# Spreading the per-token expert work of the last 32 tokens over both table passes, with a wider two-column down pass and new homes for the copied token rows

A Trainium2 kernel in raw Bass, reviewed for correctness before it was run.

## The reference

~~~python
import math
import jax
import jax.numpy as jnp
from jax import lax
import numpy as np
D_MODEL = 1024
BATCH = 1
SEQ = 256
DEPTH = 1
MEM_LEN = 256
NSA_HEAD_DIM = 64
NSA_WIDTH = D_MODEL // 2
NSA_HEADS = NSA_WIDTH // NSA_HEAD_DIM
NSA_KV_GROUPS = 2
NSA_Q_PER_KV = NSA_HEADS // NSA_KV_GROUPS
CMP_BLOCK = 32
CMP_STRIDE = 16
CMP_HIDDEN = 2 * NSA_HEAD_DIM
SLC_BLOCK = 64
SLC_TOPN = 16
SLC_QBLOCK = 64
WIN = 512
WIN_QBLOCK = 128
FORCE_SCORE = 1e4
HG_DK = 128
HG_DV = HG_DK
HG_HEADS = (D_MODEL - NSA_WIDTH) // HG_DK
HG_CHUNK = 64
XA_HEADS = 4
XA_HEAD_DIM = D_MODEL // XA_HEADS
PEER_HEADS = 8
PEER_NKEYS = 128
PEER_N_EXPERTS = PEER_NKEYS * PEER_NKEYS
PEER_DKEY = 128
PEER_TOPK = 16
PEER_TOKEN_BLOCK = 128
IN_SPLITS = (NSA_WIDTH,) + (NSA_KV_GROUPS * NSA_HEAD_DIM,) * 6 + (NSA_HEADS * 3,) + (HG_HEADS * HG_DK, HG_HEADS * HG_DK, HG_HEADS * HG_DV, HG_HEADS * HG_DV)
IN_COLS = sum(IN_SPLITS)
LN_EPS = 1e-5
NEG_INF = -1e30
DEEPNORM_ALPHA = (2.0 * DEPTH) ** 0.25
DEEPNORM_BETA = (8.0 * DEPTH) ** -0.25
kernel_name = 'nsa_hgrn2_peer_deepnorm_hybrid'
def _layer_norm(x, g, b):
    xf = x.astype(jnp.float32)
    mu = jnp.mean(xf, axis=-1, keepdims=True)
    var = jnp.mean(jnp.square(xf - mu), axis=-1, keepdims=True)
    y = (xf - mu) * lax.rsqrt(var + LN_EPS)
    return (y * g.astype(jnp.float32) + b.astype(jnp.float32)).astype(x.dtype)
def _masked_softmax(s, mask):
    return jax.nn.softmax(jnp.where(mask, s, NEG_INF), axis=-1)
def _compress(blocks, pos_emb, w1, w2):
    b, nc, l, g, dh = blocks.shape
    h = (blocks + pos_emb[None, None, :, None, :]).transpose(0, 1, 3, 2, 4).reshape(b, nc, g, l * dh)
    return jax.nn.gelu(h @ w1) @ w2
def _nsa(q, k_cmp, v_cmp, k_slc, v_slc, k_win, v_win, gate_logits, cmp_pos, cmp_w1, cmp_w2):
    B, S = q.shape[0], q.shape[1]
    G, R, Dh = NSA_KV_GROUPS, NSA_Q_PER_KV, NSA_HEAD_DIM
    scale = Dh ** -0.5
    qg = q.reshape(B, S, G, R, Dh)
    pos = np.arange(S)
    n_cmp = (S - CMP_BLOCK) // CMP_STRIDE + 1
    cmp_idx = np.arange(n_cmp)[:, None] * CMP_STRIDE + np.arange(CMP_BLOCK)[None, :]
    kc = _compress(k_cmp[:, cmp_idx], cmp_pos[0], cmp_w1[0], cmp_w2[0])
    vc = _compress(v_cmp[:, cmp_idx], cmp_pos[1], cmp_w1[1], cmp_w2[1])
    cmp_valid = cmp_idx[:, -1][None, :] <= pos[:, None]
    s_cmp = jnp.einsum('bsgrd,bngd->bgrsn', qg, kc).astype(jnp.float32) * scale
    p_cmp = _masked_softmax(s_cmp, cmp_valid) * cmp_valid.any(-1)[:, None]
    o_cmp = jnp.einsum('bgrsn,bngd->bsgrd', p_cmp.astype(vc.dtype), vc)
    n_slc = S // SLC_BLOCK
    n_top = min(SLC_TOPN, n_slc)
    slc_start = np.arange(n_slc) * SLC_BLOCK
    cmp_start = np.arange(n_cmp) * CMP_STRIDE
    overlap = ((cmp_start[:, None] < slc_start[None, :] + SLC_BLOCK)
               & (cmp_start[:, None] + CMP_BLOCK > slc_start[None, :])).astype(np.float32)
    imp = jnp.einsum('bgrsn,nj->bsgj', p_cmp, jnp.asarray(overlap))
    cur = pos // SLC_BLOCK
    jb = np.arange(n_slc)
    forced = (jb[None] == 0) | (jb[None] == cur[:, None]) | (jb[None] == cur[:, None] - 1)
    future = jb[None] > cur[:, None]
    sel_score = jnp.where(future[None, :, None, :], -jnp.inf,
                          jnp.where(forced[None, :, None, :], FORCE_SCORE, imp))
    _, sel_idx = lax.top_k(sel_score, n_top)
    ks_b = k_slc.reshape(B, n_slc, SLC_BLOCK, G, Dh).transpose(0, 3, 1, 2, 4)
    vs_b = v_slc.reshape(B, n_slc, SLC_BLOCK, G, Dh).transpose(0, 3, 1, 2, 4)
    nqb = S // SLC_QBLOCK
    q_blocks = qg.reshape(B, nqb, SLC_QBLOCK, G, R, Dh).swapaxes(0, 1)
    i_blocks = sel_idx.reshape(B, nqb, SLC_QBLOCK, G, n_top).swapaxes(0, 1)
    p_blocks = jnp.asarray(pos.reshape(nqb, SLC_QBLOCK))
    b_ix = jnp.arange(B)[:, None, None, None]
    g_ix = jnp.arange(G)[None, None, :, None]
    def slc_block(args):
        qb, ib, pb = args
        kg = ks_b[b_ix, g_ix, ib]
        vg = vs_b[b_ix, g_ix, ib]
        s = jnp.einsum('bqgrd,bqgnld->bqgrnl', qb, kg).astype(jnp.float32) * scale
        key_pos = ib[..., None] * SLC_BLOCK + jnp.arange(SLC_BLOCK)
        ok = (key_pos <= pb[None, :, None, None, None])[:, :, :, None]
        s = jnp.where(ok, s, NEG_INF)
        p = jax.nn.softmax(s.reshape(B, SLC_QBLOCK, G, R, n_top * SLC_BLOCK), axis=-1).reshape(s.shape)
        return jnp.einsum('bqgrnl,bqgnld->bqgrd', p.astype(vg.dtype), vg)
    o_slc = lax.map(slc_block, (q_blocks, i_blocks, p_blocks)).swapaxes(0, 1).reshape(B, S, G, R, Dh)
    nwb = S // WIN_QBLOCK
    band = np.arange(nwb)[:, None] * WIN_QBLOCK + np.arange(WIN + WIN_QBLOCK)[None, :]
    key_pos_w = band - WIN
    q_pos_w = pos.reshape(nwb, WIN_QBLOCK)
    win_ok = ((key_pos_w[:, None, :] <= q_pos_w[:, :, None])
              & (key_pos_w[:, None, :] > q_pos_w[:, :, None] - WIN)
              & (key_pos_w[:, None, :] >= 0))
    pad = ((0, 0), (WIN, 0), (0, 0), (0, 0))
    kband = jnp.pad(k_win, pad)[:, band].swapaxes(0, 1)
    vband = jnp.pad(v_win, pad)[:, band].swapaxes(0, 1)
    qw = qg.reshape(B, nwb, WIN_QBLOCK, G, R, Dh).swapaxes(0, 1)
    def win_block(args):
        qb, kb, vb, mb = args
        s = jnp.einsum('bqgrd,bkgd->bgrqk', qb, kb).astype(jnp.float32) * scale
        p = _masked_softmax(s, mb[None, None, None])
        return jnp.einsum('bgrqk,bkgd->bqgrd', p.astype(vb.dtype), vb)
    o_win = lax.map(win_block, (qw, kband, vband, jnp.asarray(win_ok))).swapaxes(0, 1).reshape(B, S, G, R, Dh)
    gates = jax.nn.sigmoid(gate_logits.astype(jnp.float32)).reshape(B, S, G, R, 3).astype(q.dtype)
    o = gates[..., 0:1] * o_cmp + gates[..., 1:2] * o_slc + gates[..., 2:3] * o_win
    return o.reshape(B, S, NSA_WIDTH)
def _hgrn2(q, f_logits, i, g, lower_bound, norm_w):
    B, S = q.shape[0], q.shape[1]
    H, Dk, Dv, C = HG_HEADS, HG_DK, HG_DV, HG_CHUNK
    nc = S // C
    lb = lower_bound[None, None]
    f = lb + (1.0 - lb) * jax.nn.sigmoid(f_logits.astype(jnp.float32).reshape(B, S, H, Dk))
    k = 1.0 - f
    log_f = jnp.log(f)
    def chunks(a, d):
        return a.astype(jnp.float32).reshape(B, nc, C, H, d).transpose(1, 0, 3, 2, 4)
    causal = np.tril(np.ones((C, C), dtype=bool))[None, None, :, :, None]
    def step(state, inp):
        qc, kc, vc, gc = inp
        b = jnp.cumsum(gc, axis=2)
        decay = jnp.exp(jnp.where(causal, b[:, :, :, None, :] - b[:, :, None, :, :], -jnp.inf))
        attn = jnp.einsum('bhtd,bhsd,bhtsd->bhts', qc, kc, decay)
        o = jnp.einsum('bhts,bhse->bhte', attn, vc) + jnp.einsum('bhtd,bhde->bhte', qc * jnp.exp(b), state)
        b_last = b[:, :, -1:, :]
        new_state = (jnp.exp(b_last[:, :, 0, :])[..., None] * state
                     + jnp.einsum('bhsd,bhse->bhde', kc * jnp.exp(b_last - b), vc))
        return new_state, o
    state0 = jnp.zeros((B, H, Dk, Dv), jnp.float32)
    _, o = lax.scan(step, state0, (chunks(q, Dk), chunks(k, Dk), chunks(i, Dv), chunks(log_f, Dk)))
    o = o.transpose(1, 0, 3, 2, 4).reshape(B, S, H, Dv)
    o = o * lax.rsqrt(jnp.mean(jnp.square(o), axis=-1, keepdims=True) + LN_EPS) * norm_w.astype(jnp.float32)
    o = o * jax.nn.silu(g.astype(jnp.float32).reshape(B, S, H, Dv))
    return o.reshape(B, S, H * Dv).astype(q.dtype)
def _hybrid_mixer(x, w_in, cmp_pos, cmp_w1, cmp_w2, lower_bound, norm_w, w_out):
    B, S, _ = x.shape
    h = x @ w_in
    offs = [int(o) for o in np.cumsum(IN_SPLITS)[:-1]]
    q_a, kc, vc, ks, vs, kw, vw, gate_a, q_b, f_b, i_b, g_b = jnp.split(h, offs, axis=-1)
    def kv(a):
        return a.reshape(B, S, NSA_KV_GROUPS, NSA_HEAD_DIM)
    o_a = _nsa(q_a.reshape(B, S, NSA_HEADS, NSA_HEAD_DIM), kv(kc), kv(vc), kv(ks), kv(vs), kv(kw), kv(vw),
               gate_a, cmp_pos, cmp_w1, cmp_w2)
    o_b = _hgrn2(q_b, f_b, i_b, g_b, lower_bound, norm_w)
    return jnp.concatenate([o_a, o_b], axis=-1) @ w_out
def _memory_cross_attention(x, mem, wq, wkv, wo):
    B, S, _ = x.shape
    M = mem.shape[1]
    q = (x @ wq).reshape(B, S, XA_HEADS, XA_HEAD_DIM)
    kvm = (mem @ wkv).reshape(B, M, 2, XA_HEADS, XA_HEAD_DIM)
    k, v = kvm[:, :, 0], kvm[:, :, 1]
    s = jnp.einsum('bshd,bmhd->bhsm', q, k).astype(jnp.float32) * XA_HEAD_DIM ** -0.5
    p = jax.nn.softmax(s, axis=-1)
    o = jnp.einsum('bhsm,bmhd->bshd', p.astype(v.dtype), v).reshape(B, S, XA_HEADS * XA_HEAD_DIM)
    return o @ wo
def _peer(x, wq, sub_keys, down, up):
    B, S, D = x.shape
    T = B * S
    t = x.reshape(T, D)
    qry = (t @ wq).reshape(T, PEER_HEADS, 2, PEER_DKEY // 2)
    s = jnp.einsum('thcd,hcnd->thcn', qry, sub_keys).astype(jnp.float32)
    s1, i1 = lax.top_k(s[:, :, 0], PEER_TOPK)
    s2, i2 = lax.top_k(s[:, :, 1], PEER_TOPK)
    cand_s = (s1[..., :, None] + s2[..., None, :]).reshape(T, PEER_HEADS, PEER_TOPK * PEER_TOPK)
    cand_i = (i1[..., :, None] * PEER_NKEYS + i2[..., None, :]).reshape(T, PEER_HEADS, PEER_TOPK * PEER_TOPK)
    top_s, top_pos = lax.top_k(cand_s, PEER_TOPK)
    expert = jnp.take_along_axis(cand_i, top_pos, axis=-1)
    gate = jax.nn.softmax(top_s, axis=-1)
    nb = T // PEER_TOKEN_BLOCK
    E = PEER_HEADS * PEER_TOPK
    def block(args):
        tb, eb, gb = args
        a = jax.nn.gelu(jnp.einsum('ted,td->te', down[eb], tb).astype(jnp.float32), approximate=False)
        return jnp.einsum('te,ted->td', (a * gb).astype(up.dtype), up[eb])
    out = lax.map(block, (t.reshape(nb, PEER_TOKEN_BLOCK, D), expert.reshape(nb, PEER_TOKEN_BLOCK, E),
                          gate.reshape(nb, PEER_TOKEN_BLOCK, E)))
    return out.reshape(B, S, D)
def setup_inputs(seed: int = 0) -> dict:
    key = jax.random.key(seed)
    ks = jax.random.split(key, 18)
    def nrm(k, shape, scale):
        return jax.random.normal(k, shape, jnp.float32) * scale
    D = D_MODEL
    return {
        'x': nrm(ks[0], (BATCH, SEQ, D), 1.0),
        'mem': nrm(ks[1], (BATCH, MEM_LEN, D), 1.0),
        'w_in': nrm(ks[2], (DEPTH, D, IN_COLS), D ** -0.5),
        'cmp_pos': nrm(ks[3], (DEPTH, 2, CMP_BLOCK, NSA_HEAD_DIM), 0.1),
        'cmp_w1': nrm(ks[4], (DEPTH, 2, CMP_BLOCK * NSA_HEAD_DIM, CMP_HIDDEN), (CMP_BLOCK * NSA_HEAD_DIM) ** -0.5),
        'cmp_w2': nrm(ks[5], (DEPTH, 2, CMP_HIDDEN, NSA_HEAD_DIM), CMP_HIDDEN ** -0.5),
        'hgrn_lb_logits': nrm(ks[6], (DEPTH + 1, HG_HEADS, HG_DK), 0.5),
        'hgrn_norm_w': 1.0 + nrm(ks[7], (DEPTH, HG_HEADS, HG_DV), 0.02),
        'w_out': nrm(ks[8], (DEPTH, D, D), D ** -0.5 * DEEPNORM_BETA),
        'xa_wq': nrm(ks[9], (DEPTH, D, D), D ** -0.5),
        'xa_wkv': nrm(ks[10], (DEPTH, D, 2 * D), D ** -0.5),
        'xa_wo': nrm(ks[11], (DEPTH, D, D), D ** -0.5 * DEEPNORM_BETA),
        'peer_wq': nrm(ks[12], (DEPTH, D, PEER_HEADS * PEER_DKEY), D ** -0.5),
        'peer_subkeys': nrm(ks[13], (DEPTH, PEER_HEADS, 2, PEER_NKEYS, PEER_DKEY // 2), (PEER_DKEY // 2) ** -0.5),
        'peer_down': nrm(ks[14], (DEPTH, PEER_N_EXPERTS, D), D ** -0.5),
        'peer_up': nrm(ks[15], (DEPTH, PEER_N_EXPERTS, D), DEEPNORM_BETA),
        'ln_g': 1.0 + nrm(ks[16], (DEPTH, 3, D), 0.02),
        'ln_b': nrm(ks[17], (DEPTH, 3, D), 0.02),
    }
def reference(x, mem, w_in, cmp_pos, cmp_w1, cmp_w2, hgrn_lb_logits, hgrn_norm_w, w_out,
              xa_wq, xa_wkv, xa_wo, peer_wq, peer_subkeys, peer_down, peer_up, ln_g, ln_b):
    lower_bounds = jnp.cumsum(jax.nn.softmax(hgrn_lb_logits.astype(jnp.float32), axis=0), axis=0)
    for l in range(DEPTH):
        mix = _hybrid_mixer(x, w_in[l], cmp_pos[l], cmp_w1[l], cmp_w2[l], lower_bounds[l], hgrn_norm_w[l], w_out[l])
        x = _layer_norm(DEEPNORM_ALPHA * x + mix, ln_g[l, 0], ln_b[l, 0])
        xa = _memory_cross_attention(x, mem, xa_wq[l], xa_wkv[l], xa_wo[l])
        x = _layer_norm(DEEPNORM_ALPHA * x + xa, ln_g[l, 1], ln_b[l, 1])
        ff = _peer(x, peer_wq[l], peer_subkeys[l], peer_down[l], peer_up[l])
        x = _layer_norm(DEEPNORM_ALPHA * x + ff, ln_g[l, 2], ln_b[l, 2])
    return x
_drawn_inputs = setup_inputs
def setup_inputs(seed=0):
    import zlib
    import numpy as np
    out = dict(_drawn_inputs(seed))
    spreads = {}
    factors = {'hgrn_norm_w': 3.239}
    for name, (base, spread) in spreads.items():
        noise = np.random.default_rng([zlib.crc32(name.encode()), seed]).standard_normal(out[name].shape)
        drawn = base * np.exp(spread * noise) if base else spread * noise
        out[name] = jnp.asarray(drawn.astype(out[name].dtype))
    for name, factor in factors.items():
        out[name] = (out[name] * factor).astype(out[name].dtype)
    return out
~~~

## The kernel before

This version passed the check below.

Parts that the change does not touch are left out, as marked.

~~~python
import numpy as np
import concourse.bass as bass
import concourse.mybir as mybir
FP32 = mybir.dt.float32
F32R = mybir.dt.float32r
BF16 = mybir.dt.bfloat16
F16 = mybir.dt.float16
U32 = mybir.dt.uint32
U16 = mybir.dt.uint16
ACT = mybir.ActivationFunctionType
ALU = mybir.AluOpType
AX = mybir.AxisListType
P = 128
D = 1024
S = 256
NT = S // P
KD = D // P
HD = 64
NH = 8
G = 2
REP = NH // G
CB, CS = 32, 16
NC = (S - CB) // CS + 1
HH = 4
XH = 4
PH = 8
TOPK = 16
NK = 128
E_TILES = NK * NK // P
ALPHA = 2.0 ** 0.25
EPS = 1e-5
VG = 2 * P + 3 * NH
RUNS = [("kc", "T", 0, 1), ("vc", "T", 0, 1), ("ks", "T", 0, 1), ("kw", "T", 0, 1), ("q", "T", 0, 4),
# ... lines 34 to 36 left out
OUTPUT_TILES = {"wo": [(0, 0), (0, 2), (1, 0), (0, 4), (0, 6), (1, 2), (1, 4), (1, 6)],
                "xo": [(0, 0), (1, 0), (0, 2), (0, 4), (0, 6), (1, 2), (1, 4), (1, 6)]}
JOINT, CROSS_JOINT = 3, 6
# ... lines 40 to 61 left out
TILES, AT, USES = plan()
N1 = len(TILES)
DEPTH = 4
EARLY = 8
FIRST, WARM = 2, 28
LAST = 8
RING = 6
GATE_SCALE = 2.0 ** 15
HALF = E_TILES // 2
TOK = 8
SPAN, SETS = P // PH, 2
APART = SPAN * SETS
SD = S - APART
GROUPS = SD // TOK
VECTOR_READS = ("wo", "xo")
# ... lines 77 to 92 left out
TAKEN = consumers()
# ... lines 94 to 102 left out
BANK, BEFORE = banks()
FIRST_HALVES = [n for n, (name, *_, last, use) in enumerate(TILES) if name in VECTOR_READS and last]
UNITS = []
for pair in range(REP // 2):
    UNITS += [(b, pair, t) for b in range(2) for t in range(NT)] + [(2, pair, 0)]
XU = len(UNITS)
def order():
# ... lines 110 to 133 left out
    for u in range(last + 1):
# ... lines 135 to 157 left out
        if UNITS[u][0] == 2:
            out.append(("gather", UNITS[u][1]))
    out.append(("feed_lo", n - 1))
    gemm(1)
# ... lines 162 to 197 left out
    out += [("feed", query[0]), ("moments", (1, 1)), ("feed", query[1]), ("feed_lo", query[0]), ("scale", (1, 1, 0)),
            ("feed_lo", query[1]), ("scale", (1, 1, 1))]
    out += [("feed", m) for m in query[2:4]] + [("feed_lo", m) for m in query[2:4]]
    out += [("part", (m, 0)) for m in query[:6]] + [("query", (0, 0)), ("turn", 5), ("turn_lo", 5)]
    out += [("part", (m, 0)) for m in query[6:]] + [("query", (1, 0))]
    out += [("part", (m, 1)) for m in query[:4]] + [("query", (0, 1)), ("turn_query", (0, 0)), ("part", (query[4], 1)),
            ("turn_query", (0, 1)), ("feed", query[4]), ("part", (query[5], 1)), ("route", 0), ("feed", query[5]),
            ("part", (query[6], 1)), ("route", 1), ("part", (query[7], 1)), ("query", (1, 1)), ("turn_query", (1, 0)),
            ("feed", query[6]), ("feed", query[7]), ("route", 2)]
    return out
ORDER = order()
DOWN, UP = N1, N1 + E_TILES
ALL = N1 + 2 * E_TILES
POOL_FROM, POOL_TO = N1, N1 + 34
DECODE = 8
WIDE = list(range(36, 62))
APART_AT = [42 + 77 * q // (APART - 1) for q in range(APART)]
COEF_AT = [APART_AT[SPAN * i + SPAN - 1] + 4 for i in range(SETS)]
RAISE_AT = [8 + 5 * q for q in range(10)] + [58 + 57 * q // 21 for q in range(APART - 10)]
GATHER_AHEAD = 5
ROWS = 3
WIDE_CHUNKS = 6
FOLDED = E_TILES - LAST
FOLD_ORDER = (2, 3, 4, 5, 0, 1, 6, 7)
ROTATE = 32
GELU_LAG, SUM_LAG = 3, 2
def down_bank(j):
    return j % 2 if j < ROTATE else (j - ROTATE) % 6
def gelu_order():
    out = []
    for j in range(E_TILES):
        if j - GELU_LAG in WIDE:
            out.append(j - GELU_LAG)
        if j not in WIDE:
            out.append(j)
    assert sorted(out) == list(range(E_TILES))
    return out
GELUS = gelu_order()
H_COUNT = [max(GELUS.index(i) for i in range(j + 1)) + 1 for j in range(E_TILES)]
DOWN_BEFORE = [max((i for i in range(j) if down_bank(i) == down_bank(j)), default=None) for j in range(E_TILES)]
DOWN_LAST = [max(i for i in range(E_TILES) if down_bank(i) == b) for b in range(6)]
DECODE_AT = [22, 24] + [32 + 2 * k for k in range(DECODE - 2)]
DECODED = [(1, 0), (1, 1), (0, 0), (0, 1)]
def slot(n):
    if n < N1:
        return n % EARLY
    if UP + E_TILES - LAST <= n < UP + E_TILES - LAST + EARLY - RING:
        return RING + n - (UP + E_TILES - LAST)
    return (n - N1 + N1 % EARLY - (EARLY - RING if n >= UP + E_TILES - LAST else 0)) % RING
def act_slot(j):
    return j % 4 + (4 if j >= E_TILES - 4 else 0)
def slots():
    held, count, before, arrived = {}, [0] * EARLY, [], []
    for n in range(ALL):
        q = slot(n)
        before.append(held.get(q))
        held[q] = n
        count[q] += 16 if n >= FIRST else 0
        arrived.append(count[q])
    return before, arrived
SLOT_BEFORE, ARRIVED = slots()
def hi_slot(n):
    q = (n - AT["xo"]) % (2 * DEPTH)
    if AT["xo"] <= n < N1 and q >= DEPTH:
        return q
    if UP + E_TILES - LAST <= n < UP + E_TILES - 4:
        return 2 * DEPTH + n % DEPTH
    return n % DEPTH
def hi_slots():
    held, before = {q: AT["xo"] - 1 for q in range(DEPTH, 2 * DEPTH)}, []
    for n in range(ALL):
        before.append(held.get(hi_slot(n)))
        held[hi_slot(n)] = n
    return before
HI_BEFORE = hi_slots()
def table_order():
    out = []
    g, turn = 0, None
    for j in range(E_TILES):
        out.append(("down", j))
        if j == 0:
            out += [("turn_query", (1, 1)), ("route", 3)]
        elif j < 3:
            out += [("route", 2 * j + 2), ("route", 2 * j + 3)]
        if j == 30:
            out.append(("softmax", 0))
        if j in DECODE_AT:
            out.append(("decode", DECODE_AT.index(j)))
        if j + GATHER_AHEAD in APART_AT:
            out.append(("gather", APART_AT.index(j + GATHER_AHEAD)))
        if j in APART_AT:
            out.append(("product", APART_AT.index(j)))
        if j - 1 in APART_AT:
            out.append(("dot", APART_AT.index(j - 1)))
        if j in COEF_AT:
            out.append(("coef", COEF_AT.index(j)))
        if j == 44:
            out.append(("index", 0))
        if 0 < g <= GROUPS and turn == j - 1:
            out.append(("apply", g - 1))
        if g < GROUPS and j >= HALF + g * 17 // 8:
            out.append(("gates", g))
            g, turn = g + 1, j
        if j == E_TILES - 3:
            out += [("act", 0), ("act", 1)]
    out += [("act", 2), ("act", 3)]
    for j in range(E_TILES):
        out.append(("up", j) if j < E_TILES - LAST else ("last", j))
        while g < 2 * GROUPS and j >= (g - GROUPS) * 43 // 20:
            out.append(("gates", g))
            g += 1
        if j + GATHER_AHEAD in RAISE_AT:
            out.append(("gather", APART + RAISE_AT.index(j + GATHER_AHEAD)))
        if j in RAISE_AT:
            out.append(("raise", RAISE_AT.index(j)))
        if j + 4 < FOLDED + 2:
            out.append(("act", j + 4))
        if j in (FOLDED - DEPTH, FOLDED - DEPTH + 1):
            first = FOLDED + 2 * (j - FOLDED + DEPTH)
            out += [("late", first), ("late", first + 1)]
        if j == FOLDED - 1:
            out += [("fold", c) for c in FOLD_ORDER] + [("act", FOLDED + 2), ("act", FOLDED + 3)]
            out += [("late", m) for m in range(FOLDED + 4, E_TILES - 1)]
        if j == E_TILES - LAST:
            out += [("act", E_TILES - 4 + i) for i in range(4)] + [("late", E_TILES - 1)]
    assert g == 2 * GROUPS
    return out
TABLE_ORDER = table_order()
class Steps:
    def __init__(self, engine, semaphore):
        self.engine, self.semaphore, self.count = engine, semaphore, 0
    def __call__(self, instruction):
        instruction.then_inc(self.semaphore, 1)
        self.count += 1
        return self.count
    def wait(self, count=None):
        self.engine.wait_ge(self.semaphore, self.count if count is None else count)
def build(nc, a):
    from contextlib import ExitStack
    ctx = ExitStack()
    with ctx:
        base = -(-nc.sbuf_base // 32) * 32
        place = {"at": base}
        def sb(name, shape, dt=FP32, at=None):
            size = int(np.prod(shape[1:])) * {FP32: 4, F32R: 4, BF16: 2, F16: 2, U32: 4}[dt]
            size = -(-size // 32) * 32
            where = place["at"] if at is None else at
            if at is None:
                place["at"] += size
            return nc.alloc_sbuf_tensor_at(name, shape, dt, offset=where)
        def ps(name, shape, dt=FP32):
            return ctx.enter_context(nc.psum_tensor(name, shape, dt))
        def sem(name):
            return ctx.enter_context(nc.semaphore(name))
# ... lines 352 to 357 left out
        hi = [sb(f"hi{i}", [P, D], F32R) for i in range(DEPTH)]
        raw, lo = [], []
        def raw_slot(i):
            at = place["at"]
            raw.append(sb(f"raw{i}", [P, D]))
            lo.append(sb(f"lo{i}", [P, D], F32R, at=at))
        for i in range(RING):
            raw_slot(i)
        R_at = place["at"]
        H = sb("H", [P, E_TILES, SD])
        rows_at = place["at"]
        rows = [sb(f"rows{i}", [P, D]) for i in range(ROWS)]
        late_at = place["at"]
        route_s = sb("route_s", [P, PH * NT, 2 * NK], at=R_at + 108 * 1024)
        place["at"] = R_at + 76 * 1024
        x_apart = [sb(f"x_apart{i}", [P, D], at=R_at + (76, 106)[i] * 1024) for i in range(SETS)]
        unit_w = sb("unit_w", [P, NT, 2, NK])
        unit_m = sb("unit_m", [P, NT, 2, TOPK])
        unit_c = sb("unit_c", [P, NT, TOPK, TOPK])
        unit_v = sb("unit_v", [P, NT, TOPK * TOPK])
        ranked_i = sb("ranked_i", [P, PH * NT, 2, TOPK], U32)
        ranked_f = sb("ranked_f", [P, PH * NT, 2, TOPK, 2], F16)
        picked_p = sb("picked_p", [P, PH * NT * TOPK], U32)
        picked_ab = sb("picked_ab", [P, 2, PH * NT * TOPK], U32)
        picked_f = sb("picked_f", [P, 2, PH * NT * TOPK], F16)
        picked_e = sb("picked_e", [P, 2, PH * NT, TOPK // 2, 2 * TOPK], F16)
        assert place["at"] <= R_at + 108 * 1024
        place["at"] = late_at
        chosen = sb("chosen", [P, 2, PH * NT, TOPK])
        chosen_s = sb("chosen_s", [P, PH * NT, TOPK])
        i1T = sb("i1T", [P, S], F16)
# ... lines 389 to 402 left out
        act_at = place["at"]
        place["at"] += 2 * SD * 4
        expert = sb("expert", [P, SETS, TOPK], U32)
        dots = sb("dots", [P, SETS, TOPK])
        coefs = sb("coefs", [P, SETS, TOPK])
        expert_tok = sb("expert_tok", [P, PH, TOPK], U32)
        apart_w = sb("apart_w", [P, SETS, TOPK])
        of_token = sb("of_token", [P, 3 * SPAN])
        raised_x = [sb(f"raised_x{i}", [P, D], at=at) for i, at in enumerate((B_at + 8192 + 4 * SD * 4, R_at + 36 * 1024))]
        turned_x = sb("turned_x", [P, KD, SD], at=R_at + 48 * 1024)
        TURNED_H = -(-(48 * 1024 + KD * SD * 4) // (SD * 4))
        assert place["at"] <= nc.sbuf_usable_end, place["at"] - nc.sbuf_usable_end
        ln_last = sb("ln_last", [P, 2, D], at=B_at)
        act_two = [sb(f"act_two{i}", [P, 2, SD], F32R, at=at)
                   for i, at in enumerate((late_at, act_at, B_at + 8192, B_at + 8192 + 2 * SD * 4))]
        place["at"] = R_at + (EARLY - RING) * 4096
        hi_last = [sb(f"hi_last{i}", [P, D], F32R) for i in range(DEPTH)]
        for i in range(4, 8):
            act_two.append(sb(f"act_two{i}", [P, 2, SD], F32R))
        H_REUSED = -(-(place["at"] - R_at) // (SD * 4))
        RAW_REUSED = -(-(EARLY - RING) * 4096 // (SD * 4))
        assert place["at"] <= R_at + 36 * 1024
        place["at"] = R_at
        for i in range(RING, EARLY):
            raw_slot(i)
# ... lines 428 to 480 left out
        QF = sb("QF", [P, HH, S])
        KB = sb("KB", [P, HH, S])
# ... lines 483 to 566 left out
        TURNED = (1, 2, 4, 6, 8, 10)
# ... lines 568 to 578 left out
        def _(sp):
# ... lines 580 to 586 left out
            for n in range(FIRST, ALL):
                if SLOT_BEFORE[n] is not None:
                    sp.wait_ge(tile_used, SLOT_BEFORE[n] + 1)
                if n == UP + E_TILES - LAST:
                    sp.wait_ge(act_lo, RAW_REUSED)
                src = a["w_stream"][n] if n < DOWN else a["down"][n - DOWN] if n < UP else a["up"][(n - UP) * P:(n - UP + 1) * P]
                sp.dma_start(raw[slot(n)][:], src).then_inc(raw_in[slot(n)], 16)
# ... lines 594 to 605 left out
        def _(pool):
# ... lines 607 to 622 left out
            pool.dma_start(x_tok[:], a["x_tok"]).then_inc(xtok_in, 16)
            for i, name in enumerate(("ln_g", "ln_b")):
                pool.dma_start(ln_gb[:, i, :], a[name][0:1, :].broadcast_to([P, D])).then_inc(ln_in, 16)
            pool.wait_ge(norm_ready, NT)
            for i, name in enumerate(("ln_g", "ln_b")):
                pool.dma_start(ln_gb[:, i, :], a[name][1:2, :].broadcast_to([P, D])).then_inc(ln_in, 16)
            pool.dma_start(subk[:], a["subk"]).then_inc(subk_in, 16)
            for dst, name in ((iota16, "iota16"), (iota, "iota")):
                pool.dma_start(dst[:], a[name]).then_inc(subk_in, 16)
            for n in range(POOL_FROM, POOL_TO):
                pool.wait_ge(hi_done, n + 1)
                pool.tensor_tensor(lo[slot(n)][:], raw[slot(n)][:], hi[hi_slot(n)][:].bitcast(FP32), ALU.subtract)\
                    .then_inc(lo_pool, 1)
            def copy_x(i):
                own = slice(P - APART + i * SPAN, P - APART + (i + 1) * SPAN)
                for h in range(PH):
                    pool.dma_start(x_apart[i][h * SPAN:(h + 1) * SPAN, :], x2[own, NT - 1, :]).then_inc(apart_x_in[i], 16)
            def save_one2(g):
                s = g % 2
# ... lines 642 to 645 left out
                if g == GROUPS:
                    for i in range(2):
                        pool.wait_ge(one2_out[i], 16 * (GROUPS // 2))
                pool.wait_ge(gates_done, g - 1)
                pool.dma_start(one2[s][:].rearrange("p k n b -> p (k n b)"), a["one2"][g - GROUPS]).then_inc(one2_back[s], 16)
            pool.wait_ge(shifted, 1)
            copy_x(0)
            pool.wait_ge(expert_ready, 1)
            for i in range(SETS):
                own = slice(P - APART + i * SPAN, P - APART + (i + 1) * SPAN)
                for h in range(PH):
                    pool.dma_start(expert[h * SPAN:(h + 1) * SPAN, i, :], expert_tok[own, h, :]).then_inc(expert_in, 16)
            pool.wait_ge(expert_in, 16 * PH * SETS)
            for what, j in TABLE_ORDER:
                if what == "gather":
                    k = j % APART
                    if j < APART:
                        pool.wait_ge(tile_used, DOWN + APART_AT[k] - GATHER_AHEAD)
                    else:
                        pool.wait_ge(tile_used, UP + RAISE_AT[k] - GATHER_AHEAD)
                    if ROWS <= j < APART + ROWS:
                        pool.wait_ge(dots_done, j - ROWS + 1)
                    elif j >= ROWS:
                        pool.wait_ge(raised, j - APART - ROWS + 1)
                    pool.indirect_dma_start(rows[j % ROWS][:], None, a["down_rows" if j < APART else "up"],
                                            bass.IndirectOffsetOnAxis(expert[:, k // SPAN, k % SPAN:k % SPAN + 1], 0))\
                        .then_inc(rows_in[j % ROWS], 16)
                elif what == "index":
                    pool.wait_ge(gate_ready, 1)
                    for i in range(SETS):
                        own = slice(P - APART + i * SPAN, P - APART + (i + 1) * SPAN)
                        for h in range(PH):
                            pool.dma_start(apart_w[h * SPAN:(h + 1) * SPAN, i, :], chosen_s[own, PH + h, :])\
                                .then_inc(apart_w_in, 16)
                    copy_x(1)
                    save_one2(0)
                elif what == "gates" and j + 1 < GROUPS:
                    save_one2(j + 1)
                elif what == "gates" and j + 1 < 2 * GROUPS:
                    load_one2(j + 1)
            pool.wait_ge(h_out, E_TILES)
            for i, name in enumerate(("ln_g", "ln_b")):
                pool.dma_start(ln_last[:, i, :], a[name][2:3, :].broadcast_to([P, D])).then_inc(ln_in, 16)
        @block.scalar
        def _(act):
            def split(n):
                act.wait_ge(raw_in[slot(n)], ARRIVED[n])
                if n == UP + E_TILES - LAST:
                    act.wait_ge(act_lo, H_REUSED)
                if HI_BEFORE[n] is not None:
                    act.wait_ge(tile_used, HI_BEFORE[n] + 1)
                act.activation(hi[hi_slot(n)][:], raw[slot(n)][:], ACT.Copy).then_inc(hi_done, 1)
            def take(n):
                name, kind, i, k0, m, cols, first, last, use = TILES[n]
                if not last or name in VECTOR_READS:
                    return
                act.wait_ge(tile_used, n + 1)
                if kind == "T":
                    src = psG[use % 2][:, 0:S]
                    if name == "hf":
                        act.activation(Fa[:, i * S:(i + 1) * S], src, ACT.Tanh, scale=0.5).then_inc(act_took, 1)
# ... lines 707 to 712 left out
                for t in range(NT):
                    src = bank[BANK[use + t]]
                    if name == "mv" and i == 0 and t == 0:
                        act.wait_ge(silu_ready, NT)
# ... lines 717 to 796 left out
            for what, i in ORDER:
# ... lines 798 to 828 left out
                elif what == "query":
# ... lines 830 to 833 left out
                    else:
                        act.wait_ge(tile_used, AT["pq"] + 4 * half + 4)
                    act.activation(q_tok[:, half * NT + t, :], bank[BANK[TILES[AT["pq"] + 4 * half][8] + t]], ACT.Copy)\
                        .then_inc(act_took, 1)
# ... lines 838 to 870 left out
            act.activation(warm[:], ident[:, 0:8], ACT.Gelu)
            for what, j in TABLE_ORDER:
                if what == "down":
                    act.wait_ge(tile_used, DOWN + j + 1)
                    src = chunk_bank(down_bank(j))
                    if j in WIDE:
                        act.activation(H[:, j, :], src[:, S:S + SD], ACT.Copy).then_inc(h_low, 1)
                    if j - GELU_LAG in WIDE:
                        act.wait_ge(h_sum, WIDE.index(j - GELU_LAG) + 1)
                        act.activation(H[:, j - GELU_LAG, :], H[:, j - GELU_LAG, :], ACT.Gelu).then_inc(h_out, 1)
                    if j not in WIDE:
                        act.activation(H[:, j, :], src[:, 0:SD], ACT.Gelu).then_inc(h_out, 1)
                    split(DOWN + j + DEPTH)
                elif what == "dot":
                    act.wait_ge(products, j + 1)
                    act.activation(rows[j % ROWS][:], rows[j % ROWS][:], ACT.Copy,
                                   accum_out=dots[:, j // SPAN, j % SPAN:j % SPAN + 1]).then_inc(dots_done, 1)
                elif what == "coef":
                    act.wait_ge(dots_done, TOPK * (j + 1))
                    act.activation(dots[:, j, :], dots[:, j, :], ACT.Gelu).then_inc(apart_gelu, 1)
                elif what == "fold" and j < WIDE_CHUNKS:
                    if j == FOLD_ORDER[0]:
                        act.wait_ge(act_lo, TURNED_H)
                    act.wait_ge(chunk_done, FOLD_ORDER.index(j) + 1)
                    act.activation(turned_x[:, j, :], chunk_bank(j)[:, SD:2 * SD], ACT.Copy).then_inc(fold_low, 1)
                elif what == "fold":
                    act.wait_ge(tile_used, UP + FOLDED)
                    act.activation(turned_x[:, j, :], chunk_bank(j)[:, 0:SD], ACT.Copy).then_inc(fold_copy, 1)
                elif what == "turn_query":
                    take_query(j)
                elif what == "route":
                    take_scores(j)
                elif what == "softmax":
                    act.wait_ge(shifted, 1)
                    act.activation(chosen_s[:], chosen_s[:], ACT.Exp).then_inc(gate_exp, 1)
                elif what == "index":
                    act.wait_ge(index_done, 3)
                    act.activation(g_hi, psO[:, 2 * S:3 * S].rearrange("p (g k) -> p g k", k=TOK), ACT.Copy, scale=GATE_SCALE).then_inc(index_out, 1)
# ... lines 909 to 911 left out
                elif what == "act":
# ... lines 913 to 916 left out
                    if 4 <= j < E_TILES - 4:
                        act.wait_ge(tile_used, UP + j - 3)
                    act.activation(act_two[act_slot(j)][:, 0, :], H[:, j, :], ACT.Copy).then_inc(act_hi, 1)
                elif what == "up" and j + DEPTH < E_TILES - LAST:
                    split(UP + j + DEPTH)
                elif what == "late":
                    split(UP + j)
            for t in range(NT):
                act.wait_ge(var_ready, 3 + 2 * NT + t)
                act.activation(std2[:, t, 0:1], mv2[:, t, 1:2], ACT.Sqrt).then_inc(std_ready, 1)
        @block.vector
        def _(dve):
# ... lines 929 to 935 left out
            def add_residual(n, tokens=range(NT)):
                name, kind, i, k0, m, cols, first, last, use = TILES[n]
                if not last:
                    return
# ... lines 940 to 942 left out
                for t in tokens:
                    if t == 0:
                        dve.wait_ge(first_half, FIRST_HALVES.index(n) + 1)
                    else:
                        dve.wait_ge(tile_used, n + 1)
                    z = dst[:, t, i * 512:(i + 1) * 512]
                    dve.scalar_tensor_tensor(out=z, in0=src[:, t, i * 512:(i + 1) * 512], scalar=ALPHA,
                                             in1=bank[BANK[use + t]], op0=ALU.mult, op1=ALU.add)\
                        .then_inc(dve_took, 1)
                    dve.wait_ge(dve_took, TAKEN[use + t][1])
                    step(dve.bn_stats(stats[:, t, i, :], z))
            def variance(t, st, m, eps=EPS):
                dve.bn_aggr(m[:, t, :], st[:, t, :, :].rearrange("p c s -> p (c s)")).then_inc(dve_step, 1)
                step.count += 1
                step.wait()
                dve.tensor_scalar(m[:, t, 1:2], m[:, t, 1:2], eps, None, ALU.add).then_inc(var_ready, 1)
            def normalize(w, t, z, m, sd, rs, gb, halves=range(2)):
                dve.wait_ge(ln_in, 32 * (w + 1))
# ... lines 961 to 1005 left out
            def weigh(u):
# ... lines 1007 to 1028 left out
                dve.tensor_tensor(p3, p3, coef[:, 0:heads].unsqueeze(2).broadcast_to([P, heads, keys]), ALU.mult)\
                    .then_inc(weighed, 1)
            def gather(p):
                dve.wait_ge(pair_hi, p + 1)
                high, low = pair_of(p)
# ... lines 1034 to 1070 left out
            LOWEST = -3.0e38
# ... lines 1072 to 1109 left out
            for what, i in ORDER:
# ... lines 1111 to 1187 left out
                elif what == "level" and i[0] < 8:
# ... lines 1189 to 1202 left out
                    else:
                        L = 1 << (j - 1)
# ... lines 1205 to 1210 left out
                    if t == 1 and j >= 1:
                        L = 1 << (j - 1)
# ... lines 1213 to 1277 left out
            def decode(i):
                t, c = DECODED[i // 2]
                first = t * PH
                units = slice(first, first + PH)
                rows = PH * TOPK // 2
                e = picked_e[:, c, units].rearrange("p u k a -> p (u k) a")
                if i % 2 == 0:
                    step(dve.tensor_tensor(e.rearrange("p n (a b) -> p n a b", b=2),
                                           iota16[:].unsqueeze(1).broadcast_to([P, rows, TOPK, 2]),
                                           picked_f[:, c, first * TOPK:(first + PH) * TOPK]
                                           .rearrange("p (n b) -> p n b", b=2).unsqueeze(2)
                                           .broadcast_to([P, rows, TOPK, 2]), ALU.is_equal))
                    step.wait()
                    step(dve.tensor_tensor(picked_e[:, c, units], picked_e[:, c, units],
# ... lines 1292 to 1325 left out
                dve.tensor_tensor(one1[s][:], same1[:].unsqueeze(1).broadcast_to([P, 2, TOK // 2, HALF, 2]),
                                  g_two[:, g % GROUPS].rearrange("p c (k b) -> p c k b", b=2).unsqueeze(3)
                                  .broadcast_to([P, 2, TOK // 2, HALF, 2]), ALU.mult).then_inc(one_ready, 1)
            def apply_gates(g):
                half, t0, s = g // GROUPS, g % GROUPS * TOK, g % 2 if g < GROUPS else 1
                if g % GROUPS == 0:
                    dve.wait_ge(h_out, H_COUNT[(half + 1) * HALF - 1])
                dve.wait_ge(gates_done, g + 1)
                h = H[:, half * HALF:(half + 1) * HALF, t0:t0 + TOK]
                dve.tensor_tensor(h, psO[:, s * 512:(s + 1) * 512].rearrange("p (k j) -> p j k", k=TOK), h, ALU.mult)\
                    .then_inc(gated, 1)
            def add_low(j):
                dve.wait_ge(h_low, WIDE.index(j) + 1)
                dve.tensor_tensor(H[:, j, :], chunk_bank(down_bank(j))[:, 0:SD], H[:, j, :], ALU.add).then_inc(h_sum, 1)
            def product(k):
                dve.wait_ge(rows_in[k % ROWS], 16 * (k // ROWS + 1))
                if k % SPAN == 0:
                    dve.wait_ge(apart_x_in[k // SPAN], 16 * PH)
                dve.tensor_tensor(rows[k % ROWS][:], rows[k % ROWS][:], x_apart[k // SPAN][:], ALU.mult)\
                    .then_inc(products, 1)
            def coefficients(i):
                if i == 0:
                    dve.wait_ge(apart_w_in, 16 * PH * SETS)
                    step(dve.memset(of_token[:], 0.0))
                    step.wait()
                    step(dve.tensor_reduce(of_token[:, SPAN:2 * SPAN], ident[:].rearrange("p (h t) -> p t h", t=SPAN),
                                           AX.X, ALU.add))
                dve.wait_ge(apart_gelu, i + 1)
                step(dve.scalar_tensor_tensor(out=coefs[:, i, :], in0=dots[:, i, :], scalar=GATE_SCALE,
                                              in1=apart_w[:, i, :], op0=ALU.mult, op1=ALU.mult))
            def raise_rows(q):
                i, k = q // SPAN, q % SPAN
                dve.wait_ge(rows_in[(APART + q) % ROWS], 16 * ((APART + q) // ROWS + 1))
                if q == 0:
                    step.wait()
                else:
                    dve.wait_ge(raised, q)
                if k == 0:
                    dve.tensor_scalar(raised_x[i][:], rows[(APART + q) % ROWS][:], coefs[:, i, 0:1], None, ALU.mult)\
                        .then_inc(raised, 1)
                else:
                    dve.scalar_tensor_tensor(out=raised_x[i][:], in0=rows[(APART + q) % ROWS][:],
                                             scalar=coefs[:, i, k:k + 1], in1=raised_x[i][:],
                                             op0=ALU.mult, op1=ALU.add).then_inc(raised, 1)
            def fold(c):
                dve.wait_ge(fold_low, FOLD_ORDER.index(c) + 1)
                dve.tensor_tensor(turned_x[:, c, :], chunk_bank(c)[:, 0:SD], turned_x[:, c, :], ALU.add).then_inc(folded, 1)
            for what, j in TABLE_ORDER:
                if what == "down":
                    rest(DOWN + j + 3)
                    if j - SUM_LAG in WIDE:
                        add_low(j - SUM_LAG)
                elif what == "product":
                    product(j)
                elif what == "coef":
                    coefficients(j)
                elif what == "raise":
                    raise_rows(j)
                elif what == "fold" and j < WIDE_CHUNKS:
                    fold(j)
                elif what == "up":
                    if j + 3 < E_TILES - LAST:
                        rest(UP + j + 3)
                elif what == "late":
                    rest(UP + j)
                elif what == "decode":
                    decode(j)
# ... lines 1393 to 1397 left out
                    if j == DECODE - 1:
                        gate_weights()
                elif what == "index":
                    dve.wait_ge(index_out, 4)
                    step(dve.tensor_tensor(g_lo, gT[:].rearrange("p (g k) -> p g k", k=TOK), g_hi, ALU.subtract))
# ... lines 1403 to 1411 left out
                elif what == "act":
                    dve.wait_ge(act_hi, j + 1)
                    dve.tensor_tensor(act_two[act_slot(j)][:, 1, :], H[:, j, :], act_two[act_slot(j)][:, 0, :].bitcast(FP32), ALU.subtract)\
                        .then_inc(act_lo, 1)
            for t in range(NT):
                if t == 0:
                    dve.wait_ge(first_half, len(FIRST_HALVES) + 1)
                for c in range(2):
                    if t == 1:
                        dve.wait_ge((third_quarter, tile_used)[c], (1, N1 + 2 * E_TILES - LAST + 1)[c])
                    z = x2[:, t, c * 512:(c + 1) * 512]
                    step(dve.scalar_tensor_tensor(out=z, in0=z, scalar=ALPHA * GATE_SCALE,
# ... lines 1424 to 1431 left out
        def _(pe):
# ... lines 1433 to 1441 left out
            def gemm(n):
# ... lines 1443 to 1482 left out
                else:
                    for t in range(NT):
# ... lines 1485 to 1493 left out
                        if t == 0 and n in FIRST_HALVES:
                            mm.then_inc(first_half, 1)
                mm.then_inc(tile_used, 1)
            def part(n, t):
                name, kind, i, k0, m, cols, first, last, use = TILES[n]
# ... lines 1499 to 1503 left out
                if name == "pq" and first:
                    pe.wait_ge(dve_took, TAKEN[BEFORE[use + t]][1])
                for kk in range(m):
                    cut = slice(kk * cols, (kk + 1) * cols)
# ... lines 1508 to 1512 left out
                if t == NT - 1:
                    mm.then_inc(tile_used, 1)
                elif last:
                    mm.then_inc(query_done if name == "pq" else first_half, 1)
# ... lines 1517 to 1635 left out
            for what, i in ORDER:
# ... lines 1637 to 1680 left out
                elif what == "level":
# ... lines 1682 to 1689 left out
                    for h in range(HH):
# ... lines 1691 to 1699 left out
                        else:
                            L = 1 << (j - 1)
# ... lines 1702 to 1742 left out
            def bank_free(j):
                if j is None:
                    return
                if j in WIDE:
                    pe.wait_ge(h_sum, WIDE.index(j) + 1)
                else:
                    pe.wait_ge(h_out, GELUS.index(j) + 1)
            def down(j):
                n = DOWN + j
# ... lines 1752 to 1758 left out
                for k in range(KD):
# ... lines 1760 to 1763 left out
                    else:
                        mm = three(out[:, 0:SD], wh[:, k, :], wl[:, k, :], b_hi[:, k, 0:SD], b_lo[:, k, 0:SD],
                                   k == 0, k == KD - 1)
                mm.then_inc(tile_used, 1)
            def gates(g):
                s = g % 2
# ... lines 1770 to 1783 left out
            def last(j0):
                for t in range(NT):
# ... lines 1786 to 1788 left out
                    if t == 1:
                        pe.wait_ge(raised, APART)
                        for i in range(SETS):
                            for c in range(2):
# ... lines 1793 to 1795 left out
                    for columns in ((0, 1),) if t == 0 else ((0,), (1,)):
                        for j in range(j0, E_TILES):
                            n = UP + j
                            s, q = hi_slot(n), act_slot(j)
                            lo_wait(n)
                            pe.wait_ge(act_lo, j + 1)
                            for left, right, st in ((0, hi[s], j == j0), (0, lo[slot(n)], False), (1, hi[s], False)):
                                for c in columns:
# ... lines 1804 to 1807 left out
                        for k in range(columns[0] * 4, columns[-1] * 4 + 4):
                            mm = pe.matmul((psS, psT)[t][0:width, k * P:(k + 1) * P], turned_x[:, k, cut], ident[:],
                                           start=False, stop=k % 4 == 3)
                        mm.then_inc(first_half if t == 0 else third_quarter if columns == (0,) else tile_used, 1)
            def up_chunk(j, c):
                n, s, two = UP + j, hi_slot(UP + j), act_two[j % 4]
# ... lines 1814 to 1822 left out
                if c == KD - 1:
                    mm.then_inc(tile_used, 1)
            def up(tiles):
                for j in tiles:
                    lo_wait(UP + j)
                    pe.wait_ge(act_lo, j + 1)
                for c in range(KD) if len(tiles) == 1 else FOLD_ORDER:
                    if tiles[0] == 0 and c < WIDE_CHUNKS:
# ... lines 1831 to 1892 left out
def kernel(x, mem, w_in, cmp_pos, cmp_w1, cmp_w2, hgrn_lb_logits, hgrn_norm_w, w_out,
# ... lines 1894 to 1921 left out
    aps = {k: nc.dram_tensor(f"in_{k}", v.shape, mybir.dt.from_np(v.dtype), kind="ExternalInput").ap()
           for k, v in arrays.items()}
    aps["one2"] = nc.dram_tensor("one2_kept", (GROUPS, P, TOK * NK), F16, kind="Internal").ap()
    aps["out"] = nc.dram_tensor("out_x", (S, D), FP32, kind="ExternalOutput").ap()
# ... lines 1926 to 1929 left out
~~~

## The change

The 32 tokens handled by row gathers get a new schedule. Set 0 takes its dot products during the down pass and its raises early in the up pass, then set 1 takes its dots and raises later in the up pass. One sorted list, `USE`, numbers every gather, and `TURN` gives each product or raise its turn in the three-deep `rows` ring. `WIDE` grows to tiles 36 to 121, so most down tiles use the wide form. `x_apart` moves: set 0 goes high in the H region, and set 1 goes into H bytes that the up pass has already consumed.

~~~diff
--- before.py
+++ after.py
@@ -209,12 +209,15 @@
 DOWN, UP = N1, N1 + E_TILES
 ALL = N1 + 2 * E_TILES
 POOL_FROM, POOL_TO = N1, N1 + 34
 DECODE = 8
-WIDE = list(range(36, 62))
-APART_AT = [42 + 77 * q // (APART - 1) for q in range(APART)]
-COEF_AT = [APART_AT[SPAN * i + SPAN - 1] + 4 for i in range(SETS)]
-RAISE_AT = [8 + 5 * q for q in range(10)] + [58 + 57 * q // 21 for q in range(APART - 10)]
+WIDE = list(range(36, 122))
+DOT_AT = [42 + 75 * q // (SPAN - 1) for q in range(SPAN)] + [E_TILES + 58 + 7 * q // 4 for q in range(SPAN)]
+RAISE_AT = [E_TILES + 5 + 7 * q // 2 for q in range(SPAN)] + [E_TILES + 91 + 27 * q // 16 for q in range(SPAN)]
+COEF_AT = [DOT_AT[SPAN * i + SPAN - 1] + 3 for i in range(SETS)]
+X_AT = E_TILES + 52
+USE = sorted([(at, "product", q) for q, at in enumerate(DOT_AT)] + [(at, "raise", q) for q, at in enumerate(RAISE_AT)])
+TURN = {(what, q): r for r, (at, what, q) in enumerate(USE)}
 GATHER_AHEAD = 5
 ROWS = 3
 WIDE_CHUNKS = 6
 FOLDED = E_TILES - LAST
@@ -269,8 +272,17 @@
         before.append(held.get(hi_slot(n)))
         held[hi_slot(n)] = n
     return before
 HI_BEFORE = hi_slots()
+def apart_work(at):
+    out = [("gather", r) for r, (when, what, q) in enumerate(USE) if when == at + GATHER_AHEAD]
+    out += [(what, q) for when, what, q in USE if when == at]
+    out += [("dot", q) for when, what, q in USE if what == "product" and when == at - 1]
+    if at == X_AT:
+        out.append(("copy_x", 1))
+    if at in COEF_AT:
+        out.append(("coef", COEF_AT.index(at)))
+    return out
 def table_order():
     out = []
     g, turn = 0, None
     for j in range(E_TILES):
@@ -282,16 +294,9 @@
         if j == 30:
             out.append(("softmax", 0))
         if j in DECODE_AT:
             out.append(("decode", DECODE_AT.index(j)))
-        if j + GATHER_AHEAD in APART_AT:
-            out.append(("gather", APART_AT.index(j + GATHER_AHEAD)))
-        if j in APART_AT:
-            out.append(("product", APART_AT.index(j)))
-        if j - 1 in APART_AT:
-            out.append(("dot", APART_AT.index(j - 1)))
-        if j in COEF_AT:
-            out.append(("coef", COEF_AT.index(j)))
+        out += apart_work(j)
         if j == 44:
             out.append(("index", 0))
         if 0 < g <= GROUPS and turn == j - 1:
             out.append(("apply", g - 1))
@@ -305,12 +310,9 @@
         out.append(("up", j) if j < E_TILES - LAST else ("last", j))
         while g < 2 * GROUPS and j >= (g - GROUPS) * 43 // 20:
             out.append(("gates", g))
             g += 1
-        if j + GATHER_AHEAD in RAISE_AT:
-            out.append(("gather", APART + RAISE_AT.index(j + GATHER_AHEAD)))
-        if j in RAISE_AT:
-            out.append(("raise", RAISE_AT.index(j)))
+        out += apart_work(E_TILES + j)
         if j + 4 < FOLDED + 2:
             out.append(("act", j + 4))
         if j in (FOLDED - DEPTH, FOLDED - DEPTH + 1):
             first = FOLDED + 2 * (j - FOLDED + DEPTH)
@@ -369,9 +371,10 @@
         rows = [sb(f"rows{i}", [P, D]) for i in range(ROWS)]
         late_at = place["at"]
         route_s = sb("route_s", [P, PH * NT, 2 * NK], at=R_at + 108 * 1024)
         place["at"] = R_at + 76 * 1024
-        x_apart = [sb(f"x_apart{i}", [P, D], at=R_at + (76, 106)[i] * 1024) for i in range(SETS)]
+        x_apart = [sb(f"x_apart{i}", [P, D], at=R_at + (102, 40)[i] * 1024) for i in range(SETS)]
+        X_H = -(-44 * 1024 // (SD * 4))
         unit_w = sb("unit_w", [P, NT, 2, NK])
         unit_m = sb("unit_m", [P, NT, 2, TOPK])
         unit_c = sb("unit_c", [P, NT, TOPK, TOPK])
         unit_v = sb("unit_v", [P, NT, TOPK * TOPK])
@@ -657,28 +660,26 @@
                     pool.dma_start(expert[h * SPAN:(h + 1) * SPAN, i, :], expert_tok[own, h, :]).then_inc(expert_in, 16)
             pool.wait_ge(expert_in, 16 * PH * SETS)
             for what, j in TABLE_ORDER:
                 if what == "gather":
-                    k = j % APART
-                    if j < APART:
-                        pool.wait_ge(tile_used, DOWN + APART_AT[k] - GATHER_AHEAD)
-                    else:
-                        pool.wait_ge(tile_used, UP + RAISE_AT[k] - GATHER_AHEAD)
-                    if ROWS <= j < APART + ROWS:
-                        pool.wait_ge(dots_done, j - ROWS + 1)
-                    elif j >= ROWS:
-                        pool.wait_ge(raised, j - APART - ROWS + 1)
-                    pool.indirect_dma_start(rows[j % ROWS][:], None, a["down_rows" if j < APART else "up"],
-                                            bass.IndirectOffsetOnAxis(expert[:, k // SPAN, k % SPAN:k % SPAN + 1], 0))\
+                    at, use, q = USE[j]
+                    pool.wait_ge(tile_used, DOWN + at - GATHER_AHEAD)
+                    if j >= ROWS:
+                        _, before, p = USE[j - ROWS]
+                        pool.wait_ge(dots_done if before == "product" else raised, p + 1)
+                    pool.indirect_dma_start(rows[j % ROWS][:], None, a["down_rows" if use == "product" else "up"],
+                                            bass.IndirectOffsetOnAxis(expert[:, q // SPAN, q % SPAN:q % SPAN + 1], 0))\
                         .then_inc(rows_in[j % ROWS], 16)
+                elif what == "copy_x":
+                    pool.wait_ge(act_lo, X_H)
+                    copy_x(j)
                 elif what == "index":
                     pool.wait_ge(gate_ready, 1)
                     for i in range(SETS):
                         own = slice(P - APART + i * SPAN, P - APART + (i + 1) * SPAN)
                         for h in range(PH):
                             pool.dma_start(apart_w[h * SPAN:(h + 1) * SPAN, i, :], chosen_s[own, PH + h, :])\
                                 .then_inc(apart_w_in, 16)
-                    copy_x(1)
                     save_one2(0)
                 elif what == "gates" and j + 1 < GROUPS:
                     save_one2(j + 1)
                 elif what == "gates" and j + 1 < 2 * GROUPS:
@@ -882,9 +883,10 @@
                         act.activation(H[:, j, :], src[:, 0:SD], ACT.Gelu).then_inc(h_out, 1)
                     split(DOWN + j + DEPTH)
                 elif what == "dot":
                     act.wait_ge(products, j + 1)
-                    act.activation(rows[j % ROWS][:], rows[j % ROWS][:], ACT.Copy,
+                    r = TURN["product", j] % ROWS
+                    act.activation(rows[r][:], rows[r][:], ACT.Copy,
                                    accum_out=dots[:, j // SPAN, j % SPAN:j % SPAN + 1]).then_inc(dots_done, 1)
                 elif what == "coef":
                     act.wait_ge(dots_done, TOPK * (j + 1))
                     act.activation(dots[:, j, :], dots[:, j, :], ACT.Gelu).then_inc(apart_gelu, 1)
@@ -1337,12 +1339,13 @@
             def add_low(j):
                 dve.wait_ge(h_low, WIDE.index(j) + 1)
                 dve.tensor_tensor(H[:, j, :], chunk_bank(down_bank(j))[:, 0:SD], H[:, j, :], ALU.add).then_inc(h_sum, 1)
             def product(k):
-                dve.wait_ge(rows_in[k % ROWS], 16 * (k // ROWS + 1))
+                r = TURN["product", k]
+                dve.wait_ge(rows_in[r % ROWS], 16 * (r // ROWS + 1))
                 if k % SPAN == 0:
                     dve.wait_ge(apart_x_in[k // SPAN], 16 * PH)
-                dve.tensor_tensor(rows[k % ROWS][:], rows[k % ROWS][:], x_apart[k // SPAN][:], ALU.mult)\
+                dve.tensor_tensor(rows[r % ROWS][:], rows[r % ROWS][:], x_apart[k // SPAN][:], ALU.mult)\
                     .then_inc(products, 1)
             def coefficients(i):
                 if i == 0:
                     dve.wait_ge(apart_w_in, 16 * PH * SETS)
@@ -1354,18 +1357,19 @@
                 step(dve.scalar_tensor_tensor(out=coefs[:, i, :], in0=dots[:, i, :], scalar=GATE_SCALE,
                                               in1=apart_w[:, i, :], op0=ALU.mult, op1=ALU.mult))
             def raise_rows(q):
                 i, k = q // SPAN, q % SPAN
-                dve.wait_ge(rows_in[(APART + q) % ROWS], 16 * ((APART + q) // ROWS + 1))
-                if q == 0:
+                r = TURN["raise", q]
+                dve.wait_ge(rows_in[r % ROWS], 16 * (r // ROWS + 1))
+                if k == 0:
                     step.wait()
                 else:
                     dve.wait_ge(raised, q)
                 if k == 0:
-                    dve.tensor_scalar(raised_x[i][:], rows[(APART + q) % ROWS][:], coefs[:, i, 0:1], None, ALU.mult)\
+                    dve.tensor_scalar(raised_x[i][:], rows[r % ROWS][:], coefs[:, i, 0:1], None, ALU.mult)\
                         .then_inc(raised, 1)
                 else:
-                    dve.scalar_tensor_tensor(out=raised_x[i][:], in0=rows[(APART + q) % ROWS][:],
+                    dve.scalar_tensor_tensor(out=raised_x[i][:], in0=rows[r % ROWS][:],
                                              scalar=coefs[:, i, k:k + 1], in1=raised_x[i][:],
                                              op0=ALU.mult, op1=ALU.add).then_inc(raised, 1)
             def fold(c):
                 dve.wait_ge(fold_low, FOLD_ORDER.index(c) + 1)
~~~

## The check

The check is the build for the chip, then a run in the instruction-level simulator with its race detector on. The run must end, and the outputs must be finite and agree with the reference within bounds. The ways it can end:

A. it passes
B. a data race: two accesses to the same memory (SBUF, PSUM or DRAM) that nothing orders, a PSUM bank conflict among them
C. a semaphore race: a wait that different increments can meet, or an increment or clear that is not ordered with a wait and can change what the wait sees
D. deadlock or hang: instructions wait on each other for ever, whether the build finds the cycle, the simulator stops, or the run times out
E. NaN or inf turns up in an output or on the way
F. wrong values: finite, but they differ from the reference by more than the check allows
G. a read of memory that was never written or still holds another tile's data, or an access out of bounds
H. the build refuses the kernel: no space, an operand or instruction that the hardware rules do not allow, or a check of the builder such as low-precision accumulation
I. the chip stops the program with an error

## The review, before the run

**Ring and semaphores of the gathers.** `USE` holds 64 entries. Turn r uses `rows[r % ROWS]` and waits for `16 * (r // ROWS + 1)`. Gather r first waits for use r-3, through `dots_done` or `raised`. Both counts rise in order of q, so `p + 1` is right. ACT takes its slot from `TURN["product", j]`. Safe.

**Progress.** Gathers sit five tiles ahead. The tightest spacing of the dots (7/4 in set 1) makes Pool wait for a dot about one tile later, and nothing that dot needs comes later in Pool's queue. `COEF_AT` is 120 and E_TILES+87, after dots 15 and 31 at 118 and E_TILES+85. The last raise is at up tile 116, before `last`. No cycle found.

**Wide tiles.** For `WIDE` up to 121, the last lagged Gelu comes at j = 124. `bank_free` waits on `h_sum` six tiles back, and DVE adds two tiles late. `gelu_order` still covers every tile. Safe.

**raised_x[0].** The first raise gather waits for `tile_used` ≥ DOWN+128, so every down matmul has ended. `k == 0` now does `step.wait()` for both sets, which covers each set's coefficients. Safe.

**x_apart[1].** It occupies R_at+40K..44K, which is H[45] to H[50]. `X_H` = ceil(45056/896) = 51, and `pool.wait_ge(act_lo, X_H)` covers both readers. At up tile 52, acts up to 55 have already been queued. Safe.

**x_apart[0].** This place deserves the least trust. It occupies R_at+104448..108544.

*Against picked_e.* The scratch starts at R_at+76K = 77824. The unit, ranked and other picked tensors before it take 14592 B, so `picked_e` covers 92416..108800. Its c = 1 half starts at 100608 with 512 B per unit. The new x_apart[0] lies on units 7 to 15 of that half.

Pool issues `copy_x(0)` straight after `pool.wait_ge(shifted, 1)`. ACT waits for `shifted` at the softmax after down 30, before the splits that DVE needs for `rest(DOWN + 35)` at down 32. So `shifted` must come before decode 2, or the old kernel would have hung.

Decode 2 is `(1, 1)` at down 32 and writes `picked_e[:, 1, 8:16]`. Decode 6 at down 40 writes units 0 to 7. DVE waits on `apart_x_in` only in `product`, from tile 42. So the copy's DMA writes and the decode's DVE writes hit the same bytes with no order. If the copy lands first, decode also destroys the token rows. The old address, 76K, overlapped only the top-k scratch that `shifted` retires.

*Against H.* 104448/896 = 116.57, so the buffer covers the tail of H[116], all of H[117] to H[120], and the start of H[121]. `DOT_AT[15]` = 42 + 75 = 117.

ACT writes H[116] and H[117] at down 116 and 117 with `act.activation(H[:, j, :], src[:, S:S + SD], ACT.Copy)`. That copy waits only for `tile_used`. DVE's product 15 reads all of x_apart[0] at position 117, and waits for `rows_in`. DVE's newest ACT wait there is `hi_done` from the split at down 116, which says nothing about H[117]. Of DVE, PE's down 117 needs nothing later than `rest(DOWN + 117)`, issued at DVE's down 114. Nothing orders the H[117] write against that read. H[116] has already replaced columns 0 to 95 by then.

The Trainium skill's architecture page says the engines run in parallel and synchronize only through semaphores, so neither order is implied. The old placements had slack: set 0 finished at 79 against H[86], and set 1 at 119 against H[121].

**Numerics and space.** The formulas are unchanged. The new addresses lie inside regions already reserved, so the build should accept them. On a chip, the overwritten rows would give wrong dots.

The first symptom should be the race detector, at the copy against decode or else at H[117] against product 15.

A 5%, B 85%, C 1%, D 2%, E 1%, F 4%, G 1%, H 1%, I 0%

Forecast: B

## The result

The version failed with a data race.

~~~text
RaceCondition: Single-core race (core 0)
WRITE(picked_e_85) without proper synchronization with prior op WRITE(x_apart0_74) that updates apart_x_in0 to 16, but this WRITE only waited on apart_x_in0 >= 0. The prior op is SDMA packets on SWDGE queue 0 (qPoolDynamic) engines 0,1,2,3,4,5,6,7,8,9,10,11,12,13,14,15 (#22 on engine 0).
Prior Instruction I-971 :  PL DMACopy wait:S[shifted]>=1 out=[dt.float32@x_apart0_74_set:[[1024, 16], [1, 1024]]] in=[dt.float32@x2_51_set+197632:[[2048, 16], [1, 1024]]] queue=qPoolDynamic mode=Copy oob_is_err=True cce_op=AluOpType.bypass single_packet=False ant_dge_precooked=False  update:S[apart_x_in0]+=16
Current Instruction I-4604 : DVE TensorTensor out=[dt.float16@picked_e_85_set+6144:[[8192, 128], [1, 2048]]] in=[dt.float16@iota16_92_set:[[32, 128], [0, 64], [1, 32]], dt.float16@picked_f_84_set+384:[[512, 128], [2, 64], [0, 16], [1, 2]]] op=AluOpType.is_equal  update:S[dve_step]++1
~~~

## The repair

A later version passed the same check. Against the failing version:

~~~diff
--- before.py
+++ after.py
@@ -366,19 +366,19 @@
         for i in range(RING):
             raw_slot(i)
         R_at = place["at"]
         H = sb("H", [P, E_TILES, SD])
         rows_at = place["at"]
         rows = [sb(f"rows{i}", [P, D]) for i in range(ROWS)]
         late_at = place["at"]
         route_s = sb("route_s", [P, PH * NT, 2 * NK], at=R_at + 108 * 1024)
         place["at"] = R_at + 76 * 1024
-        x_apart = [sb(f"x_apart{i}", [P, D], at=R_at + (102, 40)[i] * 1024) for i in range(SETS)]
+        x_apart = [sb(f"x_apart{i}", [P, D], at=R_at + (213, 80)[i] * 512) for i in range(SETS)]
         X_H = -(-44 * 1024 // (SD * 4))
         unit_w = sb("unit_w", [P, NT, 2, NK])
         unit_m = sb("unit_m", [P, NT, 2, TOPK])
         unit_c = sb("unit_c", [P, NT, TOPK, TOPK])
         unit_v = sb("unit_v", [P, NT, TOPK * TOPK])
         ranked_i = sb("ranked_i", [P, PH * NT, 2, TOPK], U32)
         ranked_f = sb("ranked_f", [P, PH * NT, 2, TOPK, 2], F16)
         picked_p = sb("picked_p", [P, PH * NT * TOPK], U32)
         picked_ab = sb("picked_ab", [P, 2, PH * NT * TOPK], U32)
~~~

## Why

**The fault.** The changed placement `x_apart = [sb(f"x_apart{i}", [P, D], at=R_at + (102, 40)[i] * 1024) for i in range(SETS)]` puts set 0's token rows on memory that the expert decoding still uses.

**The bytes.** The scratch begins at R_at + 76 KiB = 77824. The tensors from `unit_w` to `picked_f` take 14592 bytes, so `picked_e`, of 16384 bytes, covers 92416 to 108800. `x_apart[0]` covers 104448 to 108544.

The message names `picked_e` from element 6144, with 2048 elements per partition. That is byte 12288, which is c = 1 and units 8 to 15, or 104704 to 108800. The two ranges share 104704 to 108544.

**The two writers.** Pool runs `pool.wait_ge(shifted, 1)` and then `copy_x(0)`, ahead of its wait for `expert_ready`. The reported DMA reads x2 from element 197632, which is partition 96 and t = 1. That is set 0, h = 0, the first of eight copies, so `apart_x_in0` goes to 16.

The reported DVE instruction is the `ALU.is_equal` of `decode`. `DECODED[1]` is `(1, 1)`, and `i % 2 == 0` makes it decode 2, which `DECODE_AT` puts at down 32. DVE waits for `apart_x_in` only in `product`, first at tile 42, hence "only waited on apart_x_in0 >= 0".

The old address, R_at + 76 KiB, lay on `unit_w`, `unit_m` and most of `unit_c`. It passed with the same wait for `shifted`.

**Which wait could help.** A decode made to wait for the copy would overwrite the token rows in good order, and on a chip the dots would use what is left. The other direction could keep them: the copy held back until the decode steps that use these bytes are done. In `TABLE_ORDER` decode 7, the last, stands at down 42 shortly before product 0, so that order leaves little time for the copy, and it does nothing about the overlap with H described below. No run shown tries it.

**The repair.** The only changed line moves `x_apart[0]` to 213 × 512 = 109056, up to 113152. That is 256 bytes past the end of `picked_e`, so the reported overlap no longer exists. This is a cure. The second entry, 80 × 512 = 40960, is the old 40 KiB rewritten. `USE`, `TURN`, the ring waits, `WIDE` and `X_H` stay as they were, so none of them had to change for the check to pass.

**A second overlap that the same line removes.** The failing buffer also lay on H[116] to H[121], while product 15 reads it at down 117. ACT's dot 15, at position 118, waits for `products` to reach 16. It follows ACT's own copies into H[116] to H[118], so those three are not held behind the product. H[119] onward are.

At 109056 the buffer begins in H[121] and ends in H[126], all written by ACT after dot 15. No run shows the checker reporting the H overlap; the message printed names the earlier race alone. A run of a placement that cures only one of the two is not shown.

The new place also covers the first 2560 bytes of `route_s`. The lines that retire `route_s` are left out. The passing run is the evidence that `shifted` comes late enough.

## On a chip

The fault can do harm on a chip: the Trainium skill's architecture page says engines synchronize only through semaphores, and no semaphore here orders the DMA against the DVE decode. By the code, a decode after the copy destroys token rows that the dots need, and a copy landing between two decode steps destroys the one-hot data. Wrong values on a chip were not run.

## The review in hindsight

The review was right, and the tool named the same pair: the copy of `x_apart[0]` against decode 2. The deciding step was to lay out the scratch in bytes. It placed `picked_e` at 92416 to 108800 and then asked which wait DVE performs before decode 2. It found `apart_x_in` waited on only in `product`, from tile 42.

It also explained why the old address had been safe, which a check of space or of H alone would not have shown.

One gap is in the secondary H argument. It names H[117] as the unordered write, but H[118] is in the same position, because ACT's `down` at 118 comes before dot 15's wait for `products`. Tracing that wait would have given the boundary, H[119], from which ACT's writes come after product 15. The forecast did not depend on it.

## What to carry to other kernels

When a buffer moves to a new offset inside shared memory, list in bytes every tensor that covers the new range, and for each find the wait that separates its last use from the buffer's first write. A wait that was enough at the old address proves nothing at the new one: `shifted` retired the first scratch tensors but not `picked_e`. If the buffer is filled before that last use, ordering the two writes does not save its contents: the fill has to wait for the last use, or the buffer has to go elsewhere. When a schedule change lengthens a buffer's life, check its end as well, against whatever next writes the same bytes.
